# A change to a kernel

A Trainium2 kernel in raw Bass. Each change is traced through the code before it is run; then its result is given, and at the end why.

## The inputs

From the reference program:

~~~python
D_MODEL = 1024
BATCH = 1
SEQ = 1024
DEPTH = 2
DEC_BATCH = 8
DEC_SEQ = 4
PAST_LEN = 1024
PAGE_SIZE = 128
N_MIXERS = 2
N_SWA_LAYERS = (DEPTH + 1) // 2
N_MLA_LAYERS = DEPTH // 2
SWA_HEADS = 16
SWA_KV_HEADS = 4
SWA_GROUP = SWA_HEADS // SWA_KV_HEADS
SWA_HEAD_DIM = 64
WINDOW = 128
SWA_BLOCK = WINDOW
MLA_HEADS = 16
MLA_Q_LORA = 384
MLA_KV_LORA = 256
MLA_NOPE = 64
MLA_ROPE = 32
MLA_V = 64
MLA_Q_BLOCK = 128
ROPE_THETA = 10000.0
N_GROUPS = 8
EXPERTS_PER_GROUP = 8
N_EXPERTS = N_GROUPS * EXPERTS_PER_GROUP
TOP_K = 2
D_EXPERT = 256
MOE_BLOCK = 128
RMS_EPS = 1e-6
NEG_INF = -1e30
kernel_name = 'hybrid_swa_mla_hmoe_step'
~~~

The reference program's inputs, by name, type and shape:

~~~text
x_prompt: float32 [1, 1024, 1024]
x_sample: float32 [8, 4, 1024]
cache_swa_k: float32 [1, 8, 128, 4, 64]
cache_swa_v: float32 [1, 8, 128, 4, 64]
cache_mla_latent: float32 [1, 80, 128, 256]
cache_mla_krope: float32 [1, 80, 128, 32]
page_table: int32 [8, 8]
norm_attn: float32 [2, 1024]
norm_ffn: float32 [2, 1024]
norm_final: float32 [1024]
swa_w_qkv: float32 [1, 1024, 1536]
swa_b_qkv: float32 [1, 1536]
swa_sinks: float32 [1, 16]
swa_w_o: float32 [1, 1024, 1024]
swa_b_o: float32 [1, 1024]
mla_w_dqkv: float32 [1, 1024, 672]
mla_norm_q: float32 [1, 384]
mla_norm_kv: float32 [1, 256]
mla_w_uq: float32 [1, 384, 1536]
mla_w_uk: float32 [1, 256, 16, 64]
mla_w_uv: float32 [1, 256, 16, 64]
mla_w_o: float32 [1, 1024, 1024]
moe_w_group: float32 [2, 1024, 8]
moe_b_group: float32 [2, 8]
moe_w_expert: float32 [2, 1024, 64]
moe_b_expert: float32 [2, 64]
moe_w_gate: float32 [2, 64, 1024, 256]
moe_w_up: float32 [2, 64, 1024, 256]
moe_w_down: float32 [2, 64, 256, 1024]
~~~

## The kernel

This version passes the check below. Parts that the changes do not touch are left out, as marked.

~~~python
from contextlib import ExitStack
import numpy as np
import concourse.bass as bass
from concourse import mybir
F32 = mybir.dt.float32
I32 = mybir.dt.int32
ACT = mybir.ActivationFunctionType
ALU = mybir.AluOpType
AX = mybir.AxisListType
P = 128
D = 1024
SEQ = 1024
NB = 8
NT = 4
NS = NB * NT
# ... lines 16 to 18 left out
KC = D // P
HEADS = 16
KVH = 4
GRP = HEADS // KVH
HD = 64
# ... lines 24 to 36 left out
NE = NG * EPG
DE = 256
HALF = P // 2
EPAIRS = NE // 2
MAXOV = 32
OVPAIRS = MAXOV // 2
NCOL = EPAIRS + OVPAIRS
RING = 3
# ... lines 45 to 103 left out
def wait_if(eng, sem, n):
    if not isinstance(n, int) or n > 0:
        eng.wait_ge(sem, n)
def wait_apart(eng, sem, n, passed):
    eng.wait_ge(sem, n)
    eng.sem_inc(passed, 1)
class Chain:
    def __init__(self, eng, sem, per_tile=0):
        self.eng, self.sem, self.per_tile, self.base, self.n = eng, sem, per_tile, 0, 0
    def tile(self, t):
        self.base, self.n = t * self.per_tile, 0
    def link(self, ins):
        self.n += 1
        ins.then_inc(self.sem, 1)
        self.eng.wait_ge(self.sem, self.base + self.n)
# ... lines 119 to 122 left out
class Phase:
# ... lines 124 to 134 left out
    def sem(self, name):
        self.taken.append(self.nc.alloc_semaphore(self.tag + name))
        return self.taken[-1]
    def sems(self, name, n):
        return [self.sem(f"{name}{i}") for i in range(n)]
def swa_attention_phase(nc, io, dram, cst, space, outer):
# ... lines 141 to 144 left out
    with ExitStack() as stack:
# ... lines 146 to 157 left out
        cache_in = c.sem("cache_in")
# ... lines 159 to 163 left out
        with ExitStack() as inner:
# ... lines 165 to 184 left out
            w_in, small_in = c.sems("w_in", 3), c.sem("small_in")
            ident_in, gain_in, const_in, zeroed, first_done, stored = (c.sem(n) for n in ("ident_in", "gain_in", "const_in", "zeroed", "first_done", "stored"))
            x_in = c.sems("x_in", 2)
            sq_done, ms_done, rms_done, rstd_done, step_done, h_done = (c.sem(n) for n in (
                "sq_done", "ms_done", "rms_done", "rstd_done", "step_done", "h_done"))
            t_made, t_done = c.sem("t_made"), c.sem("t_done")
            qkv_made, q_done, kv_done, klast_done = c.sem("qkv_made"), c.sem("q_done"), c.sem("kv_done"), c.sem("klast_done")
            s_made, s_done, p_done = c.sem("s_made"), c.sem("s_done"), c.sem("p_done")
            pT_made, pT_done, o_made, o_done = (c.sem(n) for n in ("pT_made", "pT_done", "o_made", "o_done"))
            es_in, es_done, rden_done = c.sem("es_in"), c.sem("es_done"), c.sem("rden_done")
            chain, kv_out = c.sem("chain"), c.sem("kv_out")
# ... lines 196 to 203 left out
            for n, key in enumerate(order):
                rounds[key] = n
            @block.sync
            def _(eng):
# ... lines 208 to 211 left out
                for n in (2, 0, 1):
                    for k in range(0, KC, 2):
                        cols = slice(512 * n, 512 * n + 512)
# ... lines 215 to 270 left out
            def _(eng):
# ... lines 272 to 287 left out
                def turned(key, t):
                    eng.wait_ge(t_made, rounds[key, t] + 1)
                    src = ps_t[:].rearrange("p (c j) -> p c j", c=4)
# ... lines 291 to 299 left out
                    eng.copy(dst, src).then_inc(t_done, 1)
# ... lines 301 to 356 left out
            def _(eng):
# ... lines 358 to 419 left out
                for m in range(NU):
# ... lines 421 to 430 left out
                    both = slice(2 * i, 2 * i + 2)
# ... lines 432 to 459 left out
            def _(eng):
                def h_turn(t, half):
                    n = rounds[f"h{half}", t]
                    eng.wait_ge(h_done, t + 1)
                    wait_if(eng, t_done, n)
                    for k in range(4):
                        ins = eng.transpose(ps_t[:, P * k:P * k + P], h[:, 4 * half + k::KC], ident[:])
                    ins.then_inc(t_made, 1)
# ... lines 468 to 513 left out
                def scores(m):
# ... lines 515 to 520 left out
                    which = slice(0, 3, 2) if t % 3 == 0 else slice(t % 3 - 1, t % 3 + 1)
# ... lines 522 to 526 left out
                def turn(m):
                    eng.wait_ge(p_done, 2 * m + 2)
                    wait_if(eng, pT_done, m)
                    for j in range(2):
                        for b in range(2):
                            ins = eng.transpose(ps_p[:, 2 * j + b, :], p[:, m % 2, j, WIN * b:WIN * b + WIN], ident[:])
                    ins.then_inc(pT_made, 1)
                def values(n):
# ... lines 535 to 540 left out
                    for b, which in enumerate((low, high)):
# ... lines 542 to 546 left out
                h_turn(0, 0)
                h_turn(0, 1)
# ... lines 549 to 557 left out
                h_turn(1, 0)
                h_turn(1, 1)
# ... lines 560 to 562 left out
                for t in range(PT):
                    step = 0
                    for i in range(PAIRS):
                        m = PAIRS * t + i
                        turn(m)
# ... lines 568 to 587 left out
                        if i >= 6 and t + 2 <= PT:
                            h_turn(t + 2, i - 6)
# ... lines 590 to 593 left out
def swa_sample_attention(nc, io, dram, cst, oT_all, w_o, caches_out, stack, q, klast, v, sink, cached, ps_t, ps_q, ps_s, ps_p, ps_o):
# ... lines 595 to 597 left out
    with ExitStack() as inner:
# ... lines 599 to 609 left out
        vn_in, outs, wo_in = c.sem("vn_in"), c.sem("outs"), c.sem("wo_in")
        (q_made, q_done, kn_done, kT_made, kT_done, s_made, nm_done, es_done, p_done, pT_made, pT_done, o_made, o_done, oT_made, copied,
         chain) = (c.sem(n) for n in ("q_made", "q_done", "kn_done", "kT_made", "kT_done", "s_made", "nm_done", "es_done", "p_done",
# ... lines 613 to 616 left out
        def rows_out(copy, odd):
            for j in range(2):
                for cc in range(2):
                    src = ps_p[HD * odd:HD * odd + HD].rearrange("p b (g r) -> p g b r", g=KVH)[:, :, :, 2 * NT * cc + NT * j:2 * NT * cc + NT * j + NT]
                    dst = oT_all[HD * j:HD * j + HD, cc::2, SEQ:SEQ + NS].rearrange("p g (b o t) -> p o g b t", o=2, t=NT)[:, odd]
                    copy(dst, src).then_inc(copied, 1)
        block = inner.enter_context(nc.Block(no_gpsimd_drain=True))
        @block.sync
        def _(eng):
# ... lines 626 to 632 left out
            for n in range(2):
                for k in range(0, KC, 2):
                    cols = slice(512 * n, 512 * n + 512)
                    eng.dma_start(w_o[:, k:k + 2, cols], io["swa_w_o"][0].rearrange("(c p) n -> p c n", p=P)[:, k:k + 2, cols]).then_inc(wo_in, 16)
            for name, src, _ in made:
                eng.dma_start(dst[name][:, 0:WIN - NT, :], io[src][0].rearrange("b w g d -> b w (g d)")[:, NT:, :]).then_inc(caches_out, 16)
# ... lines 639 to 652 left out
        def _(eng):
# ... lines 654 to 656 left out
            for g in range(KVH):
                r = slice(HD * (g % 2), HD * (g % 2) + HD)
                src = flat[0:HD, NS * GRP * g:NS * GRP * (g + 1)].rearrange("p (j b t) -> p b j t", j=GRP, b=NB)
                eng.tensor_copy(qs[r, :, g // 2, 0:GRP * NT].rearrange("p b (j t) -> p b j t", j=GRP), src).then_inc(q_done, 1)
            eng.wait_ge(q_made, 2)
            for g in range(KVH):
                r = slice(HD * (g % 2), HD * (g % 2) + HD)
                src = ps_p[0:HD, 0, NS * g:NS * g + NS].rearrange("p (b t) -> p b t", b=NB)
                eng.tensor_copy(kT[r, :, g // 2, WIN:], src).then_inc(kn_done, 1)
            ch.link(eng.tensor_tensor(picked[:], sink[:], owner[:], ALU.mult))
            ch.link(eng.tensor_reduce(sinkr[:], picked[:], AX.X, ALU.add))
            for n in range(3):
                nb = min(3, NB - 3 * n)
                at = slice(3 * n, 3 * n + nb)
                eng.wait_ge(s_made, n + 1)
                ch.link(eng.tensor_tensor(s[:, at, :], banks[n][:, 0:nb * NK].rearrange("p (b k) -> p b k", b=nb),
                                          bias[:].unsqueeze(1).to_broadcast([P, nb, NK]), ALU.add))
                ch.link(eng.tensor_reduce(nm[:, at], s[:, at, :], AX.X, ALU.max, negate=True))
                ch.link(eng.tensor_scalar(es[:, at], nm[:, at], sinkr[:], 0.0, ALU.add, ALU.min))
                ch.link(eng.tensor_scalar(nm[:, at], es[:, at], sinkr[:], None, ALU.subtract))
# ... lines 677 to 686 left out
            for half in range(2):
                at = slice(4 * half, 4 * half + 4)
                eng.wait_ge(o_made, half + 1)
                eng.tensor_tensor(o[:, at, :], rows[half], rden[:, at].unsqueeze(2).to_broadcast([P, 4, HD]), ALU.mult).then_inc(o_done, 1)
# ... lines 691 to 693 left out
        def _(eng):
            def keep_busy(n):
                for _ in range(n):
                    eng.transpose(ps_t[:, 0:P], ident[:], ident[:])
# ... lines 698 to 713 left out
            for b in range(NB):
# ... lines 715 to 717 left out
                for g in range(KVH):
                    r = slice(HD * (g % 2), HD * (g % 2) + HD)
# ... lines 720 to 722 left out
            keep_busy(12)
# ... lines 724 to 743 left out
            keep_busy(8)
def tail_phase(nc, io, dram, cst, layer, space, lg, gates):
# ... lines 746 to 754 left out
    with ExitStack() as stack:
# ... lines 756 to 763 left out
        xT = c.sb("xT", [P, 2, KC, P])
        act = c.sb("act", [P, DE])
        table_row = c.sb("table_row", [P, 1])
        h = c.sb("h", [P, 2, DE])
# ... lines 768 to 788 left out
        fold = c.sb("fold", [P, 2, EPAIRS])
        cols = c.sb("cols", [P, 2, EPAIRS])
        padded = c.sb("padded", [P, EPAIRS])
        part = c.sb("part", [P, 9, NE])
        cnt, nov, excl = (c.sb(n, [P, NE]) for n in ("cnt", "nov", "excl"))
        run = c.sb("run", [P, 2, NE])
        cnt_i = c.sb("cnt_i", [P, NE], I32)
        over = c.sb("over", [P, MAXOV + 1])
        pairs_i = c.sb("pairs_i", [P, 1], I32)
        ecol, base, isov, pos, blk = (c.sb(n, [P, T, 2]) for n in ("ecol", "base", "isov", "pos", "blk"))
        int_a, int_b = (c.sb(n, [P, T, 2], I32) for n in ("int_a", "int_b"))
        vcol = c.sb("vcol", [P, OVPAIRS])
        ps_y = c.ps("ps_y", [P, 2, 512])
        ps_x = c.ps("ps_x", [P, D])
        ps_gu = c.ps("ps_gu", [P, 2, 2, DE])
        ps_h = c.ps("ps_h", [P, 2, P])
        ps_v = c.ps("ps_v", [P, 512])
        ps_r, ps_c = ps_gu[:, 0, 0, 0:NG + NE], ps_gu[:, 1, 0, :]
        norm_in, wr_in, b_r_in, wiped = c.sem("norm_in"), c.sem("wr_in"), c.sem("b_r_in"), c.sem("wiped")
        x_in, x1_out, h_out = c.sems("x_in", 2), c.sems("x1_out", 2), c.sems("h_out", 2)
        (yo_made, biased, x1_done, sq_done, ms_done, rms_done, ho_done, hoT_made, hoT_done, r_made, r_done, oh_done, cum_made,
         tbl_in, tbl_made, toks_done, rows_done, exp_in, exp_done, chain) = (c.sem(n) for n in (
             "yo_made", "biased", "x1_done", "sq_done", "ms_done", "rms_done", "ho_done", "hoT_made", "hoT_done", "r_made", "r_done",
             "oh_done", "cum_made", "tbl_in", "tbl_made", "toks_done", "rows_done", "exp_in", "exp_done", "chain"))
        gu_in, down_in = c.sems("gu_in", RING), c.sems("down_in", RING)
        xg_in, y_out = c.sems("xg_in", 3), c.sems("y_out", 2)
        (xT_made, xT_done, gu_made, act_done, h_done, hT_made, hT_done, y_made, y0_done, y1_done, ov_in, ov_made, over_done) = (
            c.sem(n) for n in ("xT_made", "xT_done", "gu_made", "act_done", "h_done", "hT_made", "hT_done",
                               "y_made", "y0_done", "y1_done", "ov_in", "ov_made", "over_done"))
        (v_w_in, v_x_in, v_y_out, v_ix, v_xT_made, v_xT_done, v_gu_made, v_act_done, v_h_done, v_hT_made, v_hT_done, v_y_made,
# ... lines 819 to 825 stand in the diff
        wu = io["moe_w_up"][layer].rearrange("e (p c) f -> e p (c f)", c=KC)
        wd = io["moe_w_down"][layer].rearrange("e (p c) n -> e p (c n)", c=2)
        rows = lambda name: dram[name].rearrange("(t p) d -> t p d", p=P)
        prompt = io["x_prompt"][0].rearrange("(t p) d -> t p d", p=P)
        block = stack.enter_context(nc.Block(no_gpsimd_drain=True))
        def each_overflow(eng, body):
            eng.wait_ge(over_done, 1)
            n = eng.value_load(over_i[0:1, MAXOV:MAXOV + 1], min_val=0, max_val=OVPAIRS)
            with eng.If(n > 0):
                body(0)
                with eng.If(n > 1):
                    with eng.Fori(1, OVPAIRS, 1) as j:
                        with eng.If(n > j):
                            body(j)
        @block.sync
        def _(eng):
            def load_gate_up(k):
                for s in range(2):
                    for n, src in enumerate((wg, wu)):
                        eng.dma_start(w[:, k % RING, s, n, :], src[2 * k + s]).then_inc(gu_in[k % RING], 16)
            def load_down(k):
                for s in range(2):
                    eng.dma_start(w[:, k % RING, s, 2, :], wd[2 * k + s]).then_inc(down_in[k % RING], 16)
# ... lines 849 to 854 stand in the diff
                    src = rows("x_attn")[t]
                else:
                    src = dram["x0"] if t == PT else prompt[t]
                eng.dma_start(x[:, i % 2, :], src).then_inc(x_in[i % 2], 16)
            def overflow(j):
                for s in range(2):
                    e = eng.value_load(over_i[0:1, bass.ds(j + s * OVPAIRS, 1)], min_val=0, max_val=NE - 1)
                    for n, src in enumerate((wg, wu, wd)):
                        eng.dma_start(w[:, EPAIRS % RING, s, n, :], src[e]).then_inc(v_w_in, 16)
                wait_apart(eng, v_y_out, 16 * j + 16, v_passed)
            load_x(0)
            load_x(1)
            for i in range(2, T):
                eng.wait_ge(x1_done, 2 * i - 2)
                load_x(i)
                if i == 2:
                    load_gate_up(0)
                    load_down(0)
            eng.wait_ge(yo_made, 2 * T)
            load_parts(1, ((1, 1), (1, 2)))
            load_parts(2, ((0, 0), (0, 1), (0, 2)))
# ... lines 876 to 886 stand in the diff
                eng.wait_ge(space["caches_out"], 32)
            eng.wait_ge(y_made, EPAIRS - RING + 1)
            each_overflow(eng, overflow)
        @block.gpsimd
        def _(eng):
            def gather(k):
                if k >= 3:
                    eng.wait_ge(xT_made, k - 2)
                eng.indirect_dma_start(out=xg[:, k % 3, :], out_offset=None, in_=dram["normed"],
                                       in_offset=bass.IndirectOffsetOnAxis(ap=toks_i[:, k:k + 1], axis=0),
                                       bounds_check=SEQ + NS - 1, oob_is_err=False).then_inc(xg_in[k % 3], 16)
            def gather_over(tok):
                eng.indirect_dma_start(out=xo[:], out_offset=None, in_=dram["normed"],
                                       in_offset=bass.IndirectOffsetOnAxis(ap=tok, axis=0),
                                       bounds_check=SEQ + NS - 1, oob_is_err=False).then_inc(v_x_in, 16)
            def overflow(j):
                if not isinstance(j, int):
                    wait_apart(eng, v_ix, 2 * j, v_passed)
                    gather_over(tok_now[:])
                wait_apart(eng, v_y_done, j + 1, v_passed)
                row = rows_i[:, EPAIRS:EPAIRS + 1] if isinstance(j, int) else row_now[:]
                eng.indirect_dma_start(out=dram["expert_rows"], out_offset=bass.IndirectOffsetOnAxis(ap=row, axis=0),
                                       in_=y[:, 0, :], in_offset=None,
                                       bounds_check=2 * (SEQ + NS) - 1, oob_is_err=False).then_inc(v_y_out, 16)
                wait_apart(eng, v_y_out, 16 * j + 16, v_passed)
            if layer == 0:
                eng.wait_ge(norm_in, 16 * NORMS)
# ... lines 914 to 922 left out
            for k in range(EPAIRS):
                if k + 3 < EPAIRS:
                    gather(k + 3)
                if k + 3 == EPAIRS:
                    eng.wait_ge(over_done, 1)
                    gather_over(toks_i[:, EPAIRS:EPAIRS + 1])
# ... lines 929 to 935 left out
            for u in range(2):
                eng.wait_ge(y_out[u], 16 * (EPAIRS // 2))
        @block.scalar
        def _(eng):
# ... lines 940 to 947 left out
            def hoT_out(i):
                eng.wait_ge(hoT_made, i + 1)
                eng.copy(xT[:, 0], ps_x[:].rearrange("p (c j) -> p c j", c=KC)).then_inc(hoT_done, 1)
            for i, t in enumerate(ORDER):
# ... lines 952 to 954 left out
                for n in range(2):
                    a = slice(512 * n, 512 * n + 512)
# ... lines 957 to 964 left out
                eng.dma_start(rows("normed")[t], y[:, sl, :]).then_inc(h_out[sl], 16)
            hoT_out(T - 1)
            eng.wait_ge(exp_in, 1)
            eng.activation(gexp[:], gexp[:], ACT.Exp).then_inc(exp_done, 1)
            eng.activation(m2[:], m2[:], ACT.Exp).then_inc(exp_done, 1)
            def xT_out(k):
                eng.wait_ge(xT_made, k + 1)
                if k >= 2:
                    eng.wait_ge(gu_made, k - 1)
                eng.copy(xT[:, k % 2], ps_x[:].rearrange("p (c j) -> p c j", c=KC)).then_inc(xT_done, 1)
            def y_copy(k):
                eng.wait_ge(y_made, k + 1)
                if k >= 2:
                    eng.wait_ge(y_out[k % 2], 16 * (k // 2))
                eng.copy(y[:, k % 2, 512:], ps_y[:, 1, :]).then_inc(y1_done, 1)
            def overflow(j):
                eng.wait_ge(v_xT_made, j + 1)
                eng.copy(xT[:, 0], ps_x[:].rearrange("p (c j) -> p c j", c=KC)).then_inc(v_xT_done, 1)
                eng.wait_ge(v_gu_made, j + 1)
                eng.activation(act[:], ps_gu[:, 0, 0, :], ACT.Silu).then_inc(v_act_done, 1)
                wait_apart(eng, v_y_out, 16 * j + 16, v_passed)
            def next_stage():
                n = space["next"]
                eng.dma_start(n["x"][:, 0, :], rows("x_ffn")[PT]).then_inc(last_in, 16)
                eng.dma_start(n["gain"], io["norm_attn"][1:2, :].partition_broadcast(P)).then_inc(last_in, 16)
                eng.dma_start(n["gain_q"], io["mla_norm_q"].partition_broadcast(P)).then_inc(last_in, 16)
                eng.dma_start(n["gain_kv"], io["mla_norm_kv"].partition_broadcast(P)).then_inc(last_in, 16)
# ... lines 992 to 1004 stand in the diff
                eng.wait_ge(x1_out[1], 16 * 4)
                next_stage()
            y_copy(EPAIRS - 1)
            if layer:
                eng.wait_ge(x1_out[0], 16 * 5)
                eng.wait_ge(x1_out[1], 16 * 4)
                eng.dma_start(space["x_last"], dram["x_ffn"].rearrange("(t p) d -> p t d", p=P)).then_inc(last_in, 16)
                eng.dma_start(space["gain_last"], io["norm_final"].rearrange("(a d) -> a d", a=1).partition_broadcast(P)).then_inc(last_in, 16)
            eng.wait_ge(h_done, EPAIRS)
            each_overflow(eng, overflow)
            eng.wait_ge(last_in, 32 if layer else 80)
        @block.vector
        def _(eng):
            ch = Chain(eng, chain)
            link = ch.link
            eng.memset(xg[:], 0.0).then_inc(wiped, 1)
            eng.memset(xo[:], 0.0).then_inc(wiped, 1)
            link(eng.tensor_copy(cnt_i[:], cst["iota"][:, 0:NE]))
            link(eng.tensor_scalar(cnt_i[:], cnt_i[:], 1, None, ALU.bitwise_and))
            link(eng.tensor_copy(par64[:], cnt_i[:]))
            link(eng.tensor_scalar(pre[:, 0, :], par64[:], 0.5, None, ALU.mult))
            link(eng.tensor_scalar(par64[:], par64[:], float(HALF), None, ALU.mult))
            link(eng.tensor_scalar(thr[:], par64[:], float(HALF), None, ALU.add))
            link(eng.tensor_scalar(aid1[:], cst["aid"][:], 1.0, None, ALU.add))
            def rows_in(i):
                if layer == 0:
# ... lines 1031 to 1036 left out
            def add_half(i, n):
                eng.wait_ge(yo_made, 2 * i + n + 1)
                a = slice(512 * n, 512 * n + 512)
                eng.tensor_tensor(x1[:, i % 2, a], ps_y[:, n, :], x[:, i % 2, a], ALU.add).then_inc(x1_done, 1)
            def add_sample(i):
# ... lines 1042 to 1044 left out
                for j in range(4):
                    a = slice(256 * j, 256 * j + 256)
# ... lines 1047 to 1067 left out
            def first_of_max(src, top, out, mask):
                link(eng.tensor_reduce(top, src, AX.X, ALU.max))
                link(eng.scalar_tensor_tensor(out=sc[:], in0=src, scalar=top, in1=cst["rank"][:], op0=ALU.is_equal, op1=ALU.mult))
# ... lines 1071 to 1095 left out
            def place(i):
# ... lines 1097 to 1104 left out
                for k, ids in enumerate((cst["aid"], aid1)):
# ... lines 1106 to 1114 left out
            for i, t in enumerate(ORDER):
# ... lines 1116 to 1133 left out
            indices(0, EPAIRS, ps_h[:, 0, 0:EPAIRS], toks_done)
# ... lines 1135 to 1153 left out
            def over_sums(step, at):
                link(eng.tensor_copy(run[:, 1 - at, 0:step], run[:, at, 0:step]))
                link(eng.tensor_tensor(run[:, 1 - at, step:], run[:, at, step:], run[:, at, 0:NE - step], ALU.add))
# ... lines 1157 to 1201 left out
            def behind(k):
# ... lines 1203 to 1226 left out
                if k == OV_FIRST + 2 * T:
                    eng.wait_ge(ov_made, 2 * T)
                    indices(EPAIRS, NCOL, ps_v[:, 0:OVPAIRS], over_done)
            def gated(k):
                eng.wait_ge(act_done, k + 1)
                if k >= 2:
                    eng.wait_ge(hT_made, k - 1)
                eng.tensor_tensor(h[:, k % 2], act[:], ps_gu[:, k % 2, 1, :], ALU.mult).then_inc(h_done, 1)
            def down_out(k):
                eng.wait_ge(hT_made, k + 1)
                if k:
                    eng.wait_ge(y_made, k)
                eng.tensor_copy(hT[:], ps_h[:]).then_inc(hT_done, 1)
                if k >= 2:
                    eng.wait_ge(y_out[k % 2], 16 * (k // 2))
                eng.wait_ge(y_made, k + 1)
                eng.tensor_copy(y[:, k % 2, 0:512], ps_y[:, 0, :]).then_inc(y0_done, 1)
            def overflow(j):
                if not isinstance(j, int):
                    eng.tensor_copy(tok_now[:], toks_i[:, bass.ds(j + EPAIRS, 1)]).then_inc(v_ix, 1)
                    eng.tensor_copy(row_now[:], rows_i[:, bass.ds(j + EPAIRS, 1)]).then_inc(v_ix, 1)
                eng.wait_ge(v_act_done, j + 1)
                eng.tensor_tensor(h[:, 0], act[:], ps_gu[:, 0, 1, :], ALU.mult).then_inc(v_h_done, 1)
                eng.wait_ge(v_hT_made, j + 1)
                eng.tensor_copy(hT[:], ps_h[:]).then_inc(v_hT_done, 1)
                eng.wait_ge(v_y_made, j + 1)
                if isinstance(j, int):
# ... lines 1254 to 1264 stand in the diff
        @block.tensor
        def _(eng):
            def project(i, n, ks=range(KC)):
                t = ORDER[i]
                if 0 in ks:
                    wait_if(eng, x1_done, 2 * i - 1 + n)
                    if i and ORDER[i - 1] == PT:
                        eng.wait_ge(x1_done, 2 * i)
                for k in ks:
                    ins = eng.matmul(ps_y[:, n, :], oT_all[:, k, P * t:P * t + P], w_o[:, k, 512 * n:512 * n + 512],
                                     start=k == 0, stop=k == KC - 1)
                if KC - 1 in ks:
                    ins.then_inc(yo_made, 1)
            def project_sample(i):
                eng.wait_ge(x1_done, 2 * i)
                for k in range(KC):
                    for j in range(4):
                        ins = eng.matmul(ps_y[NS * j:NS * j + NS, 0, 0:256], oT_all[:, k, SEQ:SEQ + NS], w_o[:, k, 256 * j:256 * j + 256],
                                         start=k == 0, stop=k == KC - 1)
                ins.then_inc(yo_made, 2)
            def ho_turn(i):
                eng.wait_ge(ho_done, i + 1)
                wait_if(eng, hoT_done, i)
                for k in range(KC):
                    ins = eng.transpose(ps_x[:, P * k:P * k + P], y[:, i % 2, k::KC], ident[:])
                ins.then_inc(hoT_made, 1)
            def route(i):
                eng.wait_ge(hoT_done, i + 1)
                wait_if(eng, r_done, i)
                for k in range(KC):
                    ins = eng.matmul(ps_r, xT[:, 0, k, :], wr[:, k, :], start=k == 0, stop=k == KC - 1)
# ... lines 1296 to 1305 left out
            def enter(i):
                eng.wait_ge(tbl_in, 4 * i + 4)
                for k in range(2):
                    ins = eng.matmul(ps_h[:, 0, 0:EPAIRS], slots[:, k, :], cols[:, k, :], start=i == 0 and k == 0, stop=i == T - 1 and k == 1)
                ins.then_inc(tbl_made, 1)
            for i, t in enumerate(ORDER):
                if t == PT:
                    project_sample(i)
                    ho_turn(i - 1)
                    route(i - 1)
                elif i == 0:
                    project(i, 0)
                    project(i, 1)
                    eng.wait_ge(wr_in, 32)
                else:
                    project(i, 0)
                    if i == 2:
                        count(0)
                    ho_turn(i - 1)
                    project(i, 1, range(2))
                    route(i - 1)
                    project(i, 1, range(2, KC))
                if i >= 2:
                    enter(i - 2)
                    count(i - 1)
            def keep_busy(n):
                for _ in range(n):
                    eng.transpose(ps_v[:, 0:P], ident[:], ident[:])
            keep_busy(14)
            ho_turn(T - 1)
            route(T - 1)
            enter(T - 2)
            keep_busy(22)
# ... lines 1339 to 1345 stand in the diff
                    eng.wait_ge(xT_done, k)
                for i in range(KC):
                    ins = eng.transpose(ps_x[:, P * i:P * i + P], xg[:, k % 3, i::KC], ident[:])
                ins.then_inc(xT_made, 1)
            def h_turn(k):
                eng.wait_ge(h_done, k + 1)
                if k:
                    eng.wait_ge(hT_done, k)
                for i in range(2):
                    ins = eng.transpose(ps_h[:, i, :], h[:, k % 2, i::2], ident[:])
                ins.then_inc(hT_made, 1)
            def gate_up(xT_now, gu_now, slot, i):
                for s in range(2):
                    r = slice(HALF * s, HALF * s + HALF)
                    ins = eng.matmul(gu_now[r], xT_now[:, i, r], w[:, slot, s, 0:2, DE * i:DE * i + DE], start=i == 0, stop=i == KC - 1)
                return ins
            def down(slot):
                for n in range(2):
                    for i in range(2):
                        for s in range(2):
                            r = slice(HALF * s, HALF * s + HALF)
                            ins = eng.matmul(ps_y[r, n, :], hT[:, i, r], w[:, slot, s, 2, D * i + 512 * n:D * i + 512 * n + 512],
                                             start=i == 0, stop=i == 1)
                return ins
            def down_pair(k):
                eng.wait_ge(hT_done, k + 1)
                eng.wait_ge(down_in[k % RING], 32 * (k // RING) + 32)
                if k:
                    eng.wait_ge(y0_done, k)
                    eng.wait_ge(y1_done, k)
                down(k % RING).then_inc(y_made, 1)
            def over_enter(n):
                eng.wait_ge(ov_in, 2 * n + 2)
                ins = eng.matmul(ps_v[:, 0:OVPAIRS], slots[:, 0, :], vcol[:], start=n == 0, stop=n == 2 * T - 1)
                ins.then_inc(ov_made, 1)
            def overflow(j):
                eng.wait_ge(v_x_in, 16 * j + 16)
                for i in range(KC):
                    ins = eng.transpose(ps_x[:, P * i:P * i + P], xo[:, i::KC], ident[:])
                ins.then_inc(v_xT_made, 1)
                eng.wait_ge(v_xT_done, j + 1)
                eng.wait_ge(v_w_in, 96 * j + 96)
                for i in range(KC):
                    ins = gate_up(xT[:, 0], ps_gu[:, 0], EPAIRS % RING, i)
                ins.then_inc(v_gu_made, 1)
                eng.wait_ge(v_h_done, j + 1)
                for i in range(2):
                    ins = eng.transpose(ps_h[:, i, :], h[:, 0, i::2], ident[:])
                ins.then_inc(v_hT_made, 1)
                eng.wait_ge(v_hT_done, j + 1)
                down(EPAIRS % RING).then_inc(v_y_made, 1)
# ... lines 1397 to 1403 stand in the diff
                    eng.wait_ge(h_done, k - 1)
                for i in range(KC):
                    ins = gate_up(xT[:, k % 2], ps_gu[:, k % 2], k % RING, i)
# ... lines 1407 to 1418 stand in the diff
            eng.wait_ge(y1_done, EPAIRS)
            each_overflow(eng, overflow)
def mla_projection_phase(nc, io, dram, cst, gates, cT, krT, c_sample, w_uv, first, first_at, qT_out):
    ident = cst["ident"]
    SC = float(QD) ** -0.5
    T = TILES
    ORDER = [PT] + list(range(PT))
    CA, CB = DQ // 4, HEADS * QD // 4
    with ExitStack() as stack:
        c = Phase(nc, stack, "p_")
        wq = c.sb("wq", [P, 3, HEADS * QD])
        c.sb("below", [P, (first_at - nc.sbuf_base) // 4 // 8 * 8])
        c.sb("first", [P, FIRST])
        assert nc.sbuf_base == first_at + 4 * FIRST, (nc.sbuf_base, first_at)
        w, gain, gain_q, gain_kv, x = (first[n] for n in ("w", "gain", "gain_q", "gain_kv", "x"))
        yr = c.sb("yr", [P, 2, 2, D])
        junk = c.sb("junk", [P, D])
        table_row = c.sb("table_row", [P, 1])
        ss, ms, rms, rstd = (c.sb(n, [P, 3]) for n in ("ss", "ms", "rms", "rstd"))
        h = c.sb("h", [P, D])
        hT = c.sb("hT", [P, KC, P])
        a = c.sb("a", [P, DQ])
        cq = c.sb("cq", [P, QL])
        cqT = c.sb("cqT", [P, 3, P])
        ckv = c.sb("ckv", [P, 2, KVL])
        kr = c.sb("kr", [P, 2, ROPE])
        t4 = c.sb("t4", [P, 4, HEADS, ROPE // 2])
# ... lines 1446 to 1452 left out
        wq_in, wv_in = c.sem("wq_in"), c.sem("wv_in")
        x_in, c_out = c.sems("x_in", 2), c.sems("c_out", 2)
        x2_out, w_in = c.sems("x2_out", 2), c.sem("w_in")
        (x2_done, sq_done, ms_done, rms_done, h_done, hT_made, hT_done, a_made, a_done, sq2_done, ms2_done, rms2_done, c_done,
         cT_made, cT_done, q_made, q_done, qr_done, qT_made, qT_done, chain) = (c.sem(n) for n in (
# ... lines 1458 to 1461 left out
        place = lambda i: slice(P * ORDER[i], P * ORDER[i] + count(i))
# ... lines 1463 to 1489 left out
        def _(eng):
            lat = io["o_mla_latent_prompt"][0, 0].rearrange("(t p) d -> t p d", p=P)
            rot = io["o_mla_krope_prompt"][0, 0].rearrange("(t p) d -> t p d", p=P)
            for i, t in enumerate(ORDER):
# ... lines 1494 to 1590 left out
        def _(eng):
# ... lines 1592 to 1606 left out
            def rotate(i, src, dst, heads, out_sem):
                r, t = count(i), ORDER[i]
                cos, sin = (cst["rope"][0:r, t:t + 1, n, :].to_broadcast([r, heads, ROPE // 2]) for n in range(2))
                lo, hi = src[:, :, 0:16], src[:, :, 16:32]
                for n, (part, f) in enumerate(((lo, cos), (hi, sin), (hi, cos), (lo, sin))):
# ... lines 1612 to 1649 left out
        def _(eng):
            def h_turn(i):
                eng.wait_ge(h_done, i + 1)
                wait_if(eng, qT_done, 2 * i - 4)
                for k in range(KC):
                    ins = eng.transpose(ps_t[:, P * k:P * k + P], h[:, k::KC], ident[:])
                ins.then_inc(hT_made, 1)
# ... lines 1657 to 1709 left out
            h_turn(0)
            for i in range(T):
# ... lines 1712 to 1725 left out
                if i + 1 < T:
                    h_turn(i + 1)
# ... lines 1728 to 1737 left out
def mla_prompt_phase(nc, io, dram, cst, cT, krT, oT_all, w_uv, wk, ahead, qT_out):
# ... lines 1739 to 1748 left out
    def blocks(n, a, b):
        if n >= 6:
            return slice(n - 6 + 2 * a, n - 6 + 2 * b - 1, 2)
        if n <= 1:
            return slice(16 + n + 2 * a, 16 + n + 2 * b - 1, 2)
        return slice(n - 2 + 4 * a, n - 2 + 4 * b - 3, 4)
# ... lines 1755 to 1764 left out
    with ExitStack() as stack:
# ... lines 1766 to 1779 left out
        wk_in, rot_in, ahead_in = c.sem("wk_in"), c.sem("rot_in"), c.sem("ahead_in")
        q_in = c.sems("q_in", 2)
        (v_made, v_done, kn_made, kn_done, s_made, nm_done, p_done, pT_half, pT_made, pT_done, pT2_done, rden_done, rd_made, rd_done,
         chain) = (
            c.sem(n) for n in ("v_made", "v_done", "kn_made", "kn_done", "s_made", "nm_done", "p_done", "pT_half",
# ... lines 1785 to 1807 left out
        def _(eng):
# ... lines 1809 to 1811 left out
            def keys_out(cc, half):
                cols = slice(512 * half, 512 * half + 512)
# ... lines 1814 to 1825 left out
            def probs_out(m):
# ... lines 1827 to 1833 left out
                at = bank(n, s)
                eng.copy(pT[g][:, s, blocks(n, 0, b), :], ps_p[:, at:at + P * b].rearrange("p (t j) -> p t j", j=P)).then_inc(pT_done, 1)
# ... lines 1836 to 1856 left out
        def _(eng):
            ch = Chain(eng, chain)
            def keys_out(cc, half):
                cols = slice(512 * half, 512 * half + 512)
# ... lines 1861 to 1907 left out
        def _(eng):
# ... lines 1909 to 1939 left out
            def turn(m):
                g, n, s = UNITS[m % NU]
                at = bank(n, s)
                after_small = m > 0 and UNITS[(m - 1) % NU][1] < 4
                eng.wait_ge(p_done, m + 1)
                if at:
                    wait_if(eng, pT2_done, bigs(m))
                elif n >= 4 and after_small:
                    wait_if(eng, pT_done, m - 1)
                else:
                    wait_if(eng, pT_done, m)
                for t in range(n + 1):
                    if t == 4:
                        ins.then_inc(pT_half, 1)
                        wait_if(eng, pT2_done, bigs(m))
                        if after_small:
                            wait_if(eng, pT_done, m)
                    ins = eng.transpose(ps_p[:, at + P * t:at + P * t + P], p[:, m % 2, P * t:P * t + P], ident[:])
                ins.then_inc(pT_made, 1)
# ... lines 1959 to 1963 left out
            def values(r, i):
# ... lines 1965 to 1971 left out
                for n, (a, b, at, start, stop) in enumerate(steps[i]):
# ... lines 1973 to 1975 left out
                    for s in range(2):
                        h0 = HD * (2 * cc + s)
                        ins = eng.matmul(ps_o[HD * s:HD * s + HD, g, P * at:P * (at + b - a)], v[:, key, h0:h0 + HD],
# ... lines 1979 to 1988 left out
            for m in range(NU * PAIRS):
                cc, u = m // NU, m % NU
                r = m // 8 - 1
                turn(m)
# ... lines 1993 to 2006 left out
def mla_sample_phase(nc, io, dram, cst, cT, krT, c_sample, oT_all, w_uv, w_uk, ahead, w_o):
# ... lines 2008 to 2016 left out
    with ExitStack() as stack:
# ... lines 2018 to 2041 left out
        w_o_in = c.sem("w_o_in")
        even_in, odd_in, third_in = c.sems("even_in", 6), c.sems("odd_in", 6), c.sems("third_in", 2)
        (wT_made, wT0_done, wT1_done, ql_made, ql_done, t_made, tA_done, tD_done, s_made, sn_done, p_done, pT_made, pA_done, pD_done,
         o_made, o_done, oT_made, oT_done, y_made, y_done, chain, den_done) = (c.sem(n) for n in (
# ... lines 2046 to 2102 left out
        def _(eng):
# ... lines 2104 to 2108 left out
            for s in range(2):
                r = slice(NOPE * s, NOPE * s + ROPE)
                ch.link(eng.tensor_copy(qrb[r].rearrange("p b h t -> p h b t"), qr[r].rearrange("p h (b t) -> p h b t", b=NB)))
            eng.wait_ge(ql_made, 1)
            for k in range(2):
                for s in range(2):
                    src = ps_s[:, 512 * s + 256 * k:512 * s + 256 * k + 256].rearrange("p (c b t) -> p c b t", c=HEADS // 2, b=NB)
                    ch.link(eng.tensor_copy(qlat[:, k].rearrange("p b (c s) t -> p s c b t", s=2)[:, s], src))
# ... lines 2117 to 2147 left out
        def _(eng):
            for half, bank in enumerate((ps_a[:].rearrange("p a b -> p (a b)"), ps_p)):
# ... lines 2150 to 2155 left out
            for cc in range(HEADS // 2):
                if cc == 4:
                    eng.wait_ge(wT1_done, 1)
                for k in range(2):
                    for s in range(2):
                        r = slice(NOPE * s, NOPE * s + NOPE)
                        at = 512 * s + 256 * k + NS * cc
                        ins = eng.matmul(ps_s[:, at:at + NS], w_ukT[r, cc, k, :], qn[r, cc, :], start=True, stop=True)
# ... lines 2164 to 2170 left out
            def turn(i, groups):
                for g in groups:
                    if g in (0, 4):
                        pages(2 * i + (g > 0))
                    m = TURNED * i + g
                    if m >= 2:
                        if (m - 2) % TURNED in BY_DVE:
                            eng.wait_ge(tD_done, vector_groups(m - 1))
                        else:
                            eng.wait_ge(tA_done, scalar_groups(m - 1))
                    if g in BY_DVE:
                        for n in range(4):
                            ins = eng.transpose(ps_a[0:QD, g % 2, P * n:P * n + P], rp[:, i % 3, 4 * (g - 4) + n, :], ident[:])
                    else:
                        j, k = g // 6, (g - 6 if g >= 6 else g)
                        for half in range(2):
                            for n in range(2):
                                ins = eng.transpose(ps_a[:, g % 2, 256 * half + P * n:256 * half + P * n + P],
                                                    places[(2 * i + j) % 6][:, 2 * k + n, P * half:P * half + P], ident[:])
                    ins.then_inc(t_made, 1)
            turn(0, range(TURNED))
            eng.wait_ge(ql_done, 1)
            for i in range(BP):
# ... lines 2194 to 2196 left out
                for half in range(2):
                    cols = slice(512 * half, 512 * half + 512)
                    for k in range(3):
                        for j in range(2):
                            b, r = 2 * i + j, slice(NOPE * j, NOPE * j + ROPE)
# ... lines 2202 to 2213 left out
                if i + 1 < BP:
                    turn(i + 1, range(6))
# ... lines 2216 to 2222 left out
                if i + 1 < BP:
                    turn(i + 1, (6, 7))
# ... lines 2225 to 2233 left out
                if i + 1 < BP:
                    turn(i + 1, (8, 9))
# ... lines 2236 to 2247 left out
def final_phase(nc, io, dram, cst, gates, space):
# ... lines 2249 to 2251 left out
    with ExitStack() as stack:
        c = Phase(nc, stack, "f_")
        x, gain = space["x_last"], space["gain_last"]
        yr = space["ring"][:].rearrange("p a s n f -> p (a s n f)")[:, 6 * KC * DE:6 * KC * DE + 2 * T * D].rearrange("p (t k d) -> p t k d", t=T, k=2)
# ... lines 2256 to 2259 left out
        chain, y_in, stored = c.sem("chain"), c.sems("y_in", T), c.sem("stored")
        w_done, made, x3_done, sq_done, ms_done, rms_done, y_done = (c.sem(n) for n in (
# ... lines 2262 to 2341 left out
def reserve_ring(nc, outer, space, layer):
    outer.enter_context(nc.sbuf_tensor(f"first{layer}", [P, 2 * 3 * KC * DE], F32, side="right"))
    first_at = nc.sbuf_top
    space["ring"] = nc.alloc_sbuf_tensor_at(f"ring{layer}", [P, RING, 2, 3, KC * DE], F32, offset=first_at)
# ... lines 2346 to 2350 left out
def build(nc, io):
    dram = {
        "x0": nc.dram_tensor("x0", (P, D), F32).ap(),
        "x_attn": nc.dram_tensor("x_attn", (ROWS, D), F32).ap(),
# ... lines 2355 to 2360 left out
    with ExitStack() as stack:
# ... lines 2362 to 2370 left out
        for layer in range(2):
            with ExitStack() as outer:
                space = reserve_rows(nc, outer, layer)
                if layer == 0:
                    space["caches_out"] = c.sem("caches_out")
                    swa_attention_phase(nc, io, dram, cst, space, outer)
                else:
                    with ExitStack() as lat:
# ... lines 2379 to 2383 left out
                        qT_out = Phase(nc, lat, "l_").sem("qT_out")
# ... lines 2385 to 2413 left out
~~~

## The check

Each version is built for the chip and then run in the instruction-level simulator with its race detector on. The run must end, and the outputs must be finite and agree with the reference within bounds. A version can fail by a data race, a semaphore race, a deadlock, NaN or inf, wrong values, a read of memory that it has not written, or a refusal by the build. The simulator fills memory that was never written with NaN and refuses most reads of bytes that still belong to an earlier tile.

## Change 1, to the kernel above

~~~diff
--- before.py
+++ after.py
@@ -819,7 +819,7 @@
          v_y_done, v_passed) = (c.sem("v_" + n) for n in (
              "w_in", "x_in", "y_out", "ix", "xT_made", "xT_done", "gu_made", "act_done", "h_done", "hT_made", "hT_done", "y_made",
              "y_done", "passed"))
-        last_in = c.sem("last_in")
+        last_in, late_in = c.sem("last_in"), c.sem("late_in")
         NORMS = 2 if layer == 0 else 1
         OV_FIRST = 10
         wg = io["moe_w_gate"][layer].rearrange("e (p c) f -> e p (c f)", c=KC)
@@ -849,6 +849,12 @@
             def load_parts(k, parts):
                 for s, n in parts:
                     eng.dma_start(w[:, k % RING, s, n, :], (wg, wu, wd)[n][2 * k + s]).then_inc((down_in if n == 2 else gu_in)[k % RING], 16)
+            def load_halves(k):
+                for half in range(2):
+                    at = slice(KC * DE // 2 * half, KC * DE // 2 * (half + 1))
+                    for s in range(2):
+                        for n, src in enumerate((wg, wu)):
+                            eng.dma_start(w[:, k % RING, s, n, at], src[2 * k + s][:, at]).then_inc((late_in if half else gu_in[k % RING]), 16)
             def load_x(i):
                 t = ORDER[i]
                 if layer:
@@ -876,11 +882,16 @@
             eng.wait_ge(ho_done, T)
             eng.wait_ge(x1_out[0], 16 * 5)
             eng.wait_ge(x1_out[1], 16 * 4)
-            load_parts(1, ((0, 0), (0, 1), (1, 0), (0, 2)))
+            load_parts(1, ((0, 0), (0, 1), (1, 0)))
+            eng.wait_ge(xg_in[0], 16)
+            load_parts(1, ((0, 2),))
             load_parts(2, ((1, 0), (1, 1), (1, 2)))
             for k in range(RING, EPAIRS):
                 eng.wait_ge(gu_made, k - RING + 1)
-                load_gate_up(k)
+                if k < EPAIRS - 1:
+                    load_gate_up(k)
+                else:
+                    load_halves(k)
                 eng.wait_ge(y_made, k - RING + 1)
                 load_down(k)
             if layer == 0:
@@ -992,13 +1003,15 @@
                 eng.dma_start(n["x"][:, 1, :], rows("x_ffn")[0]).then_inc(last_in, 16)
             xT_out(0)
             for k in range(EPAIRS):
+                if k == EPAIRS - 1:
+                    y_copy(k - 1)
                 eng.wait_ge(gu_made, k + 1)
                 if k:
                     eng.wait_ge(h_done, k)
                 eng.activation(act[:], ps_gu[:, k % 2, 0, :], ACT.Silu).then_inc(act_done, 1)
                 if k + 1 < EPAIRS:
                     xT_out(k + 1)
-                if k:
+                if 0 < k < EPAIRS - 1:
                     y_copy(k - 1)
             if layer == 0:
                 eng.wait_ge(x1_out[0], 16 * 5)
@@ -1254,11 +1267,13 @@
                     eng.wait_ge(y_out[0], 16 * (EPAIRS // 2))
                 eng.tensor_copy(y[:, 0, :], ps_y[:].rearrange("p a b -> p (a b)")).then_inc(v_y_done, 1)
                 wait_apart(eng, v_y_out, 16 * j + 16, v_passed)
-            for k in range(EPAIRS):
+            for k in range(EPAIRS - 1):
                 gated(k)
                 if k:
                     down_out(k - 1)
                 behind(k)
+            down_out(EPAIRS - 2)
+            gated(EPAIRS - 1)
             down_out(EPAIRS - 1)
             eng.wait_ge(y1_done, EPAIRS)
             each_overflow(eng, overflow)
@@ -1339,7 +1354,7 @@
             count(T - 1)
             keep_busy(12)
             enter(T - 1)
-            keep_busy(64)
+            keep_busy(44)
             def turn(k):
                 eng.wait_ge(xg_in[k % 3], 16 * (k // 3) + 16)
                 if k:
@@ -1397,7 +1412,7 @@
                 wait_apart(eng, v_y_out, 16 * j + 16, v_passed)
             eng.wait_ge(toks_done, 1)
             turn(0)
-            for k in range(EPAIRS):
+            for k in range(EPAIRS - 1):
                 eng.wait_ge(xT_done, k + 1)
                 eng.wait_ge(gu_in[k % RING], 64 * (k // RING) + 64)
                 if k >= 2:
@@ -1407,12 +1422,22 @@
                     if i == 3 and k:
                         h_turn(k - 1)
                 ins.then_inc(gu_made, 1)
-                if k + 1 < EPAIRS:
-                    turn(k + 1)
+                turn(k + 1)
                 if k:
                     down_pair(k - 1)
                 if OV_FIRST + 1 <= k < OV_FIRST + 1 + 2 * T:
                     over_enter(k - OV_FIRST - 1)
+            k = EPAIRS - 1
+            h_turn(k - 1)
+            down_pair(k - 1)
+            eng.wait_ge(xT_done, k + 1)
+            for i in range(KC):
+                if i == 0:
+                    eng.wait_ge(gu_in[k % RING], 64 * (k // RING) + 64)
+                if i == KC // 2:
+                    eng.wait_ge(late_in, 64)
+                ins = gate_up(xT[:, k % 2], ps_gu[:, k % 2], k % RING, i)
+            ins.then_inc(gu_made, 1)
             h_turn(EPAIRS - 1)
             down_pair(EPAIRS - 1)
             eng.wait_ge(y0_done, EPAIRS)
~~~

### Trace

1. The diff, hunk by hunk.
 - A semaphore `late_in` is allocated beside `last_in`.
 - SP gains `load_halves(k)`, which writes `w[:, k % RING, s, n, at]` and increments `gu_in` or `late_in`.
 - SP splits the parts of pair 1, adds a wait on `xg_in[0]`, and uses `load_halves` for the last pair.
 - ACT moves `y_copy(30)` ahead of the activation of pair 31.
 - DVE's loop stops at 30; `down_out(30)` moves ahead of `gated(31)`, and `behind(31)` goes.
 - PE: `keep_busy(64)` becomes 44 (`ps_v`).
 - PE's loop stops at 30; pair 31 is written out, with `h_turn(30)` and `down_pair(30)` ahead of its gate and up matmuls, and a split wait.

2. Constants. `NE` is 64, so `EPAIRS` is 32 and the last pair is k=31; `RING` is 3, so 31 uses slot 1. `KC*DE` is 2048 and `KC // 2` is 4. T is 9 (8 prompt tiles and the sample tile).

3. Do the halves cover what PE reads? `at` is 0:1024, then 1024:2048. `gate_up` reads `DE * i:DE * i + DE`, so i=0..3 reads 0:1024 and i=4..7 reads 1024:2048. The wait on `late_in` stands at i=4, ahead of the first read of the second half. The source `src[2 * k + s]` is [128, 2048] after the rearrange to `e p (c f)`, and `[:, at]` is [128, 1024], the same shape as the destination. Both halves are plain fp32 DRAM to SBUF copies with 4 KiB rows, legal on SP's queue.

4. Counts for the loads. On `gu_in[1]` the pairs are 1, 4, ..., 31, eleven of them. Ten bring 640, and half 0 of pair 31 brings 4 copies of 16, so 704. PE waits for `64 * (31 // 3) + 64` = 704. `late_in` gets 4 copies of 16 = 64, and PE waits for 64. Both are full totals, which the Trainium skill (DMA: Bandwidth & Descriptors) requires: only the full count means all bytes landed. Several copies share one semaphore, but the wait is for their sum, so an early partial completion cannot meet it.

5. Is slot 1 free when the halves are written? Its earlier reader is pair 28. SP waits `gu_made, k - RING + 1` = 29, so the gate and up matmuls of pair 28 have completed. `load_down(31)` follows `y_made` 29, after the down matmuls of pair 28. Closed.

6. Pair 1's parts. `(1,1)` and `(1,2)` come first, then `(0,0), (0,1), (1,0)`, then `(0,2)`. `gu_in[1]` gets 16+48 = 64 and `down_in[1]` gets 16+16 = 32, as PE waits. Part `(0,2)` only moves later, so any space it shares with earlier data is released no sooner than before.

7. Can SP's wait on `xg_in[0]` never end, or be met by the wrong increments? `gather(k)` increments `xg_in[k % 3]`; the first on index 0 is gather 0, the next is gather 3. Gather 3 sits behind `eng.wait_ge(xT_made, k - 2)` = 1, and `turn(0)` on PE increments that only after its own wait for 16 on `xg_in[0]`. So the first 16 come from gather 0 alone. Gather 0 needs the token table, made from routing on PE, DVE and ACT; the only things those take from SP are the `x` loads, issued earlier in SP's order, and `load_x` ends before these lines. PE's first need of the delayed parts is `gate_up(1)`, after `turn(0)`. The issue lines of the first three gathers are left out; `turn(0)` needs gather 0 in any case. No cycle.

8. PE, ACT and DVE at the end, followed by value.
 - PE, k=30: `gate_up(30)` with `h_turn(29)` inside, `gu_made`=31, `turn(31)`, `down_pair(29)` giving `y_made`=30. `turn(31)` needs `xT_done` 31, already awaited by PE at the top of k=30.
 - ACT, k=30: waits `gu_made` 31 and `h_done` 30, activates, `act_done`=31; `xT_out(31)` waits `xT_made` 32 and `gu_made` 30; then `y_copy(29)` waits `y_made` 30, giving `y1_done`=30.
 - DVE, k=30: `gated(30)` gives `h_done`=31; `down_out(29)` gives `hT_done`=30 and `y0_done`=30.
 - PE then runs `h_turn(30)`: waits `h_done` 31 and `hT_done` 30, gives `hT_made`=31.
 - DVE `down_out(30)`: `hT_made` 31, `y_made` 30, gives `hT_done`=31, then awaits `y_made` 31.
 - PE `down_pair(30)`: `hT_done` 31, `y0_done` 30, `y1_done` 30, gives `y_made`=31.
 - ACT `y_copy(30)` and DVE's second copy proceed: `y1_done`=31, `y0_done`=31.
 - PE `gate_up(31)`: `xT_done` 32 and the weights, gives `gu_made`=32; ACT gives `act_done`=32; `gated(31)` gives `h_done`=32.
 - PE `h_turn(31)`: `h_done` 32, `hT_done` 31; `down_out(31)`: `y_made` 31; `down_pair(31)`: y0 and y1 at 31.
 Every wait has an earlier producer, and no engine sits ahead of what another needs.

9. The lost wait: the written-out pair 31 has no `h_done, k - 1`, which guarded `ps_gu[:, 1]` against pair 29. `h_turn(30)` waits for `h_done` 31, which is stronger. ACT's read of pair 29's gate also precedes that, since `gated(29)` waited on `act_done` 30. The bank of `ps_gu[:, 1]` is [2, 256] fp32 = 2 KiB, and pair 30's readers use the other bank, so no collision arises.

10. Other reuse in the new order. `act`: ACT writes pair 31 after `h_done` 31. `h[:, 1]`: `gated(31)` waits `hT_made` 30, the transpose of pair 29. `hT`: `down_out(31)` waits `y_made` 31. `ps_h`: `h_turn(31)` waits `hT_done` 31. `ps_y`: `down_pair(31)` waits for both copies of pair 30. `y[:, 0]` for pair 30 waits `y_out[0]` at 240, which are the 15 scatters of pairs 0 to 28. All ordered by semaphores.

11. Coverage of `y_copy`: k=1..30 does 0..29, the head of k=31 does 30, the line after the loop does 31, each once. `down_out` does 0..29 in the loop, then 30 and 31. `turn(k + 1)` for k up to 30 reaches 31. `over_enter` runs for k=11..28, still inside the loop.

12. Is `behind(31)` empty? Most of its body is left out. The printed end fires at `k == OV_FIRST + 2 * T` = 28, with `ov_made` at its final 18 and `over_done` produced, so the overflow work ends there. Nothing printed remains for 31; unseen lines leave some doubt.

13. `keep_busy(44)` removes twenty dummy transposes into `ps_v`, without semaphores; no count depends on them. The first `over_enter` writes that bank with `start`, and transposes and matmuls on PE write PSUM in issue order, by the Trainium skill's PSUM page.

14. The overflow path. Its weights use slot 32 % 3 = 2, last held by pair 29; SP still waits `y_made` 30. PE enters after y0 and y1 reach 32, DVE after `y1_done` 32, ACT after `h_done` 32. `late_in` has been awaited by PE, so no load of a second half is left in flight. One more semaphore is small, though the total is not printed.

15. Weighing. No fault was found. The riskiest new access is the second half of slot 1 read at i=4, closed by `eng.wait_ge(late_in, 64)`; next is `ps_gu[:, 1]`, closed by `h_turn(30)`'s wait for `h_done` 31. The remaining doubt is the unprinted part of `behind`. The forecast is a pass.

Verdict before the run: it passes the check (chance of passing: 90 in 100).

### Result

The version passed the check.

## Why change 1 passed

A near version failed with a semaphore race:

~~~text
SemaphoreRace: PE (I-8310) waits for semaphore $132 m0_gu_in1 >= 704, which can be met by SP (I-4120) (incremented it to 656), SP (I-4121) (incremented it to 672), SP (I-4122) (incremented it to 688), SP (I-4123) (incremented it to 704) and also by SP (I-4124) (incremented it to 720), SP (I-4125) (incremented it to 736), SP (I-4126) (incremented it to 752), SP (I-4127) (incremented it to 768): on hardware the wait may pass after either.
~~~

From that version to this one:

~~~diff
--- before.py
+++ after.py
@@ -820,5 +820,5 @@
              "w_in", "x_in", "y_out", "ix", "xT_made", "xT_done", "gu_made", "act_done", "h_done", "hT_made", "hT_done", "y_made",
              "y_done", "passed"))
-        last_in = c.sem("last_in")
+        last_in, late_in = c.sem("last_in"), c.sem("late_in")
         NORMS = 2 if layer == 0 else 1
         OV_FIRST = 10
@@ -855,5 +855,5 @@
                     for s in range(2):
                         for n, src in enumerate((wg, wu)):
-                            eng.dma_start(w[:, k % RING, s, n, at], src[2 * k + s][:, at]).then_inc(gu_in[k % RING], 16)
+                            eng.dma_start(w[:, k % RING, s, n, at], src[2 * k + s][:, at]).then_inc((late_in if half else gu_in[k % RING]), 16)
             def load_x(i):
                 t = ORDER[i]
@@ -1433,6 +1433,8 @@
             eng.wait_ge(xT_done, k + 1)
             for i in range(KC):
-                if i % 4 == 0:
-                    eng.wait_ge(gu_in[k % RING], 64 * (k // RING) + 64 + 16 * i)
+                if i == 0:
+                    eng.wait_ge(gu_in[k % RING], 64 * (k // RING) + 64)
+                if i == KC // 2:
+                    eng.wait_ge(late_in, 64)
                 ins = gate_up(xT[:, k % 2], ps_gu[:, k % 2], k % RING, i)
             ins.then_inc(gu_made, 1)
~~~

The last pair, k=31, is loaded in two halves into slot 1, and PE starts on the first half while the second may still be in flight. That is where it could most easily break: the first wait must count only first-half copies.

`gu_in[1]` serves pairs 1, 4, ..., 31. Ten earlier pairs leave it at 640, and the four first-half copies bring it to 704, PE's threshold. `(late_in if half else gu_in[k % RING])` sends the other four copies to `late_in`, so nothing can take `gu_in[1]` past 704. `eng.wait_ge(late_in, 64)` at `i == KC // 2` then guards columns 1024 to 2047, which i=4 to 7 read.

The near version put all eight copies on `gu_in[1]` and waited for 704 at i=0 and 768 at i=4. Its message shows this: I-4120 to I-4123 raise the count from 640 to 704, and I-4124 to I-4127 from 704 to 768, so the wait "may pass after either".

The rule is in the message and on the skill's DMA page: DMAs in flight on one semaphore can fill each other's count, and completion is not FIFO per issuing engine. So on a chip PE could read first-half bytes that have not landed (not run).

The trace in hindsight. The forecast was right. Step 4 decided it: 704 and 64 are the full totals of `gu_in[1]` and `late_in`, and step 3 matched each half to i=0..3 and i=4..7.

Step 7 is false where it says "PE's first need of the delayed parts is `gate_up(1)`". The parts behind the `xg_in[0]` wait are `(0, 2)` of pair 1, a down weight, and `(1, 0), (1, 1), (1, 2)` of pair 2. The first need is `gate_up(2)`; `down_pair(1)` follows it. The conclusion of no cycle stands.

Step 7's "the only things those take from SP are the `x` loads" rested on left-out lines, as did step 12 on `behind(31)`. The pass settles both doubts for the simulated run.

To carry over. When a DMA load is split so that a consumer can start on its first part, check that no later part's increments can reach the semaphore of the first wait before that wait has passed, unless they are ordered after the increments which that wait counts; here a second semaphore did it.
